# A change to a kernel

A Trainium2 kernel in Tile. Each change is traced through the code before it is run; then its result is given, and at the end why.

## The inputs

From the reference program:

~~~python
D_MODEL = 1024
BATCH = 1
SEQ = 1024
DEPTH = 2
CHUNK = 64
N_A_LAYERS = DEPTH // 2
N_B_LAYERS = DEPTH - N_A_LAYERS
GMLP_BLOCK = 128
GMLP_WIDTH = D_MODEL
GMLP_GROUPS = 8
GMLP_GROUP_DIM = GMLP_WIDTH // GMLP_GROUPS
N_HEADS = 16
HEAD_DIM = D_MODEL // N_HEADS
LEFT_CHUNKS = 8
BAND = (LEFT_CHUNKS + 1) * CHUNK
PAD = LEFT_CHUNKS * CHUNK
REL_CLIP = 128
REL_SIZE = 2 * REL_CLIP + 1
D_FF = ((8 * D_MODEL // 3 + 127) // 128) * 128
CONV_WIDTH = 3
EPS = 1e-6
NEG_INF = -1e30
kernel_name = "hybrid_gmlp_chunkattn_yoco_convffn"
_drawn_inputs = setup_inputs
def setup_inputs(seed: int = 0) -> dict:
    key = jax.random.key(seed)
    ks = jax.random.split(key, 20)
    nrm = lambda k, shape, s: jax.random.normal(k, shape, jnp.float32) * s
    gain = lambda k, shape: 1.0 + nrm(k, shape, 0.02)
    HD = N_HEADS * HEAD_DIM
    return {
        "x": nrm(ks[0], (BATCH, SEQ, D_MODEL), 1.0),
        "a_norm_g": gain(ks[1], (N_A_LAYERS, D_MODEL)),
        "a_w_in": nrm(ks[2], (N_A_LAYERS, D_MODEL, 2 * GMLP_WIDTH), D_MODEL ** -0.5),
        "a_v_norm_g": gain(ks[3], (N_A_LAYERS, GMLP_WIDTH)),
        "a_w_s": nrm(ks[4], (N_A_LAYERS, GMLP_GROUPS, GMLP_BLOCK, GMLP_BLOCK), GMLP_BLOCK ** -0.5),
        "a_b_s": 1.0 + nrm(ks[5], (N_A_LAYERS, GMLP_GROUPS, GMLP_BLOCK), 0.01),
        "a_w_out": nrm(ks[6], (N_A_LAYERS, GMLP_WIDTH, D_MODEL), GMLP_WIDTH ** -0.5),
        "kv_norm_g": gain(ks[7], (D_MODEL,)),
        "w_kv": nrm(ks[8], (D_MODEL, 2 * HD), D_MODEL ** -0.5),
        "b_norm_g": gain(ks[9], (N_B_LAYERS, D_MODEL)),
        "b_w_q": nrm(ks[10], (N_B_LAYERS, D_MODEL, HD), D_MODEL ** -0.5),
        "b_rel_bias": nrm(ks[11], (N_B_LAYERS, N_HEADS, REL_SIZE), 0.5),
        "b_w_o": nrm(ks[12], (N_B_LAYERS, HD, D_MODEL), HD ** -0.5),
        "f_norm_g": gain(ks[13], (DEPTH, D_MODEL)),
        "f_w_in": nrm(ks[14], (DEPTH, D_MODEL, 2 * D_FF), D_MODEL ** -0.5),
        "f_conv_w": nrm(ks[15], (DEPTH, CONV_WIDTH, 2 * D_FF), CONV_WIDTH ** -0.5),
        "f_conv_b": nrm(ks[16], (DEPTH, 2 * D_FF), 0.01),
        "f_w_down": nrm(ks[17], (DEPTH, D_FF, D_MODEL), D_FF ** -0.5),
        "final_norm_g": gain(ks[18], (D_MODEL,)),
    }
def setup_inputs(seed=0):
    import zlib
    import numpy as np
    out = dict(_drawn_inputs(seed))
    spreads = {}
    factors = {'a_norm_g': 2.825,
     'a_v_norm_g': 6.2,
     'a_b_s': 8.0,
     'kv_norm_g': 8.0,
     'b_norm_g': 8.0,
     'f_norm_g': 3.267,
     'f_conv_b': 6.822,
     'final_norm_g': 8.412,
     'b_rel_bias': 3.492}
    for name, (base, spread) in spreads.items():
        noise = np.random.default_rng([zlib.crc32(name.encode()), seed]).standard_normal(out[name].shape)
        drawn = base * np.exp(spread * noise) if base else spread * noise
        out[name] = __import__('jax').numpy.asarray(drawn.astype(out[name].dtype))
    for name, factor in factors.items():
        out[name] = (out[name] * factor).astype(out[name].dtype)
    return out
~~~

## The kernel

This version passes the check below. Parts that the changes do not touch are left out, as marked.

~~~python
from contextlib import ExitStack
import numpy as np
import concourse.bass as bass
import concourse.tile as tile
from concourse import mybir
from concourse._compat import with_exitstack
F32 = mybir.dt.float32
F32R = mybir.dt.float32r
AF = mybir.ActivationFunctionType
ALU = mybir.AluOpType
AX = mybir.AxisListType
PSUM = bass.MemoryType.PSUM
DRAM = bass.MemoryType.DRAM
P = 128
# ... lines 15 to 27 stand in the diff
C_CW = 48
C_CB = C_CW + 2 * 3 * 2 * NF
C_B256 = C_CB + 2 * 2 * NF
C_N = C_B256 + NH
def f32(ap):
    return ap.bitcast(F32)
@with_exitstack
def trunk(ctx: ExitStack, tc: tile.TileContext, x, a_win, a_wst, a_bs, a_wout, w_kv, w_q, w_o,
          f_win, f_wdown, bias, cst, consts, fgain, out):
    nc = tc.nc
    V, S, G = nc.vector, nc.scalar, nc.gpsimd
    ctx.enter_context(tc.manual_schedule(engines={mybir.EngineType.PE}))
    clock, pending, inside = [0.0], [], [False]
    def tick(n=H):
        clock[0] += max(n / 2400, 0.107) + 0.0025
        if inside[0]:
            return
        inside[0] = True
        while pending and pending[0][0] <= clock[0]:
            pending.pop(0)[2]()
        inside[0] = False
    def put_off(us, fn):
        pending.append((clock[0] + us, len(pending), fn))
        pending.sort(key=lambda e: e[0])
    def catch_up():
        while pending:
            pending.pop(0)[2]()
# ... lines 55 to 61 stand in the diff
        psum["ctx"] = ExitStack()
        psum["a"] = psum["ctx"].enter_context(tc.tile_pool(name="pj", bufs=bufs, space=PSUM, reuse_waits="tile"))
        psum["s"] = psum["ctx"].enter_context(tc.tile_pool(name="sm", bufs=4, space=PSUM, reuse_waits="tile"))
        psum["n"] = n
    def close_psum():
        psum["ctx"].close()
    def psA(name):
        return psum["a"].tile([P, psum["n"]], F32, tag="pj", name=name)
    def psS(name):
        return psum["s"].tile([P, H], F32, tag="sm", name=name)
# ... lines 72 to 80 left out
    G.memset(mhalf, -0.5)
    def col(c):
        return cc[:, c:c + 1]
    def split(hi, lo, src, eng=V):
        S.copy(hi, src)
        eng.tensor_tensor(lo, src, f32(hi), op=ALU.subtract)
    def mm3(ps, terms):
        n = len(terms)
        for i, (wh, wl, xh, xl) in enumerate(terms):
            nc.tensor.matmul(ps, wh, xh, start=i == 0, stop=False)
            tick(ps.shape[1])
            nc.tensor.matmul(ps, wl, xh, start=False, stop=False)
            tick(ps.shape[1])
# ... lines 94 to 100 stand in the diff
            G.tensor_tensor(raw, raw, cc[:, gain:gain + KD].unsqueeze(2).broadcast_to([P, KD, P]), op=ALU.mult)
        hi = pool.tile([P, KD, P], F32R, tag="whi", name="whi")
        lo = pool.tile([P, KD, P], F32R, tag="wlo", name="wlo")
        split(hi, lo, raw)
        return hi, lo
    def proj(ps, w, xs):
        for _ in products(ps, w, xs, range(KD), KD - 1):
            pass
    def products(ps, w, xs, ks, last):
        wh, wl = w
        n = ps.shape[1]
        for k in ks:
            while xs[k] is None:
                pending.pop(0)[2]()
            nc.tensor.matmul(ps, wh[:, k, :], xs[k][0], start=k == 0, stop=False)
            tick(n)
            yield
            nc.tensor.matmul(ps, wl[:, k, :], xs[k][0], start=False, stop=False)
            tick(n)
            yield
        for k in ks:
            nc.tensor.matmul(ps, wh[:, k, :], xs[k][1], start=False, stop=k == last)
            tick(n)
            yield
    class Halves:
        def __init__(self, tiles):
            self.tiles = [t.rearrange("p (k c) -> p k c", c=P) for t in tiles]
        def __getitem__(self, i):
            return self.tiles[i[1] // 4][i[0], i[1] % 4, i[2]]
    def load_w_y(src):
        raw = wr.tile([P, KD, P], F32, tag="raw", name="raw")
        nc.sync.dma_start(raw, src)
        ys = [new_y() for _ in range(2)]
        for i in range(2):
            split(*ys[i], raw.rearrange("p k c -> p (k c)")[:, halves[i]])
        return tuple(Halves(t) for t in zip(*ys))
    def rstd_of(ms, n, pool):
        v = pool.tile([P, NB], F32, tag="st", name="st")
        r = pool.tile([P, NB], F32, tag="st", name="st")
        V.tensor_scalar(v[:, :n], ms, EPS, None, op0=ALU.add)
        G.tensor_tensor(r[:, :n], v[:, :n], mhalf[:, :n], op=ALU.pow)
        return r
    def spread(r, pool):
        dg = pool.tile([P, 4, P], F32, tag="f", name="dg")
        V.tensor_tensor(dg, ident.unsqueeze(1).broadcast_to([P, 4, P]),
                        r[:, 0:4].unsqueeze(2).broadcast_to([P, 4, P]), op=ALU.mult)
        bc = psS("bc")
# ... lines 148 to 154 stand in the diff
            S.activation(a, h, AF.Square)
        else:
            sq = pool.tile([P, H], F32, tag="f", name="sq")[:, 0:h.shape[1]]
            S.activation(sq, h, AF.Square)
            (V if m % 2 else G).tensor_tensor(a, a, sq, op=ALU.add)
    def rstd_rows(acc, pool, n=4):
        pm = psS("pm")
        for i in range(n):
            for j in range(2):
                nc.tensor.matmul(pm[:, i:i + 1], acc[j][:, i * P:(i + 1) * P], mean1, start=j == 0, stop=j == 1)
        return rstd_of(pm[:, 0:n], n, pool)
    def new_y():
        return yp.tile([P, H], F32R, tag="yh", name="yh"), yp.tile([P, H], F32R, tag="yl", name="yl")
    def norm_tile(h, bc, k, gain, pool):
        y = pool.tile([P, H], F32, tag="f", name="y")
        if gain is None:
            V.tensor_tensor(y, h, bc, op=ALU.mult)
        else:
            V.scalar_tensor_tensor(y, h, col(gain + k), bc, op0=ALU.mult, op1=ALU.mult)
        yh, yl = new_y()
        split(yh, yl, y, V if k % 2 else G)
        return yh, yl
# ... lines 177 to 200 stand in the diff
        wsh = a1.tile([P, KD, P], F32R, name="wsh")
        wsl = a1.tile([P, KD, P], F32R, name="wsl")
        bsb = a1.tile([P, KD, P], F32, name="bsb")
        def load_x(t):
            hs = halves[t]
            st = a2.tile([P, 4], F32, tag="xst", name="xst")
            st2 = a2.tile([P, 4, 2], F32, tag="xst2", name="xst2")
            xs = []
            for i in range(4):
                x2 = []
                for j in range(2):
                    x2.append(a8.tile([P, H], F32, tag="x", name="xt"))
                xs.append(x2)
# ... lines 214 to 221 left out
            def part(k):
                hk = h[k][:, hs]
                yh, yl = ys[t][k] = new_y()
# ... lines 225 to 235 left out
        def first_rstd(r):
            rb = a2.tile([P, H], F32, tag="rb", name="rb")
            S.copy(rb, spread(r, npl))
            return rb
        def gate(ys, rb, w):
# ... lines 241 to 256 left out
            for g in range(KD):
# ... lines 258 to 266 left out
                put_off(2.2, lambda g=g, vT=vT: value(g, vT))
            gs = [None] * KD
            def spatial(g, u):
                vn = npl.tile([P, H], F32, tag="f", name="vn")
                V.tensor_tensor(vn.rearrange("p (n c) -> p n c", c=P), vs[g].rearrange("p (n c) -> p n c", c=P),
                                vr[0][:, 0:4].unsqueeze(2).broadcast_to([P, 4, P]), op=ALU.mult)
                vh = a2.tile([P, H], F32R, tag="vh", name="vh")
                vl = a2.tile([P, H], F32R, tag="vl", name="vl")
                split(vh, vl, vn)
                put_off(1.5 + 1.5 * (g == 0), lambda: mix(g, u, vh, vl))
            def mix(g, u, vh, vl):
                sp = psS("sp")
# ... lines 279 to 285 stand in the diff
                V.tensor_tensor(s, s, u, op=ALU.mult)
                gh = yp.tile([P, H], F32R, tag="yh", name="gh")
                gl = yp.tile([P, H], F32R, tag="yl", name="gl")
                split(gh, gl, s)
                gs[g] = (gh, gl)
            for g in range(KD):
                w = load_w(a_win[g])
                ps = psA("ups")
                proj(ps, w, ys)
                u = a2.tile([P, H], F32, tag="u", name="u")
                V.tensor_tensor(u, ps, rb[0], op=ALU.mult)
                S.activation(u, u, AF.Gelu_apprx_tanh)
                put_off(5.0 if g == 0 else 0, lambda g=g, u=u: spatial(g, u))
# ... lines 299 to 309 stand in the diff
        ys = [[None] * KD, [None] * KD]
        load, transpose, part, stats = load_x(0)
        rb0, rb1 = [], []
        with tc.manual_schedule(engines={mybir.EngineType.Activation, mybir.EngineType.DVE}):
            load(0)
            for k in range(4):
                transpose(k, psA("xT"))
            for k in range(4):
                part(k)
            w = load_w(a_win[KD])
# ... lines 320 to 326 left out
        def load_ws():
            wsf = wr.tile([P, KD, P], F32, tag="raw", name="wsf")
# ... lines 329 to 331 left out
            split(wsh, wsl, wsf)
        put_off(15, load_ws)
        gs = gate(ys[0], rb0, w)
        load, transpose, part, stats = load_x(1)
        load(0)
        load(1)
        catch_up()
        r1 = stats()
        for k in range(KD):
            put_off(2.0 * k, lambda k=k: (transpose(k, psS("xT")), part(k)))
        put_off(16, lambda: rb1.append(first_rstd(r1)))
        acc = out_a(0, gs)
# ... lines 344 to 453 stand in the diff
    h_ctx.close()
    LAST = KD - 1
    os_ = [[None] * KD, [None] * KD]
    rows = [(slice(0, 64), slice(64, P)), (slice(64, P), slice(0, 64))]
    def psO(name):
        return psum["a"].tile([P, H], F32, tag="po", name=name)
    def psP(name):
        return psum["a"].tile([P, H], F32, tag="pr", name=name)
    def load_o(k, t):
# ... lines 463 to 468 stand in the diff
        QE, QS, KM, KS = ([b1.tile([P, T], F32R, name=f"{n}{c}") for c in range(2)] for n in ("qe", "qs", "km", "ks"))
        VH, VL = ([b1.tile([P, NB, P], F32R, name=f"{n}{c}") for c in range(2)] for n in ("vh", "vl"))
        for c in range(2):
            own, oth = rows[c]
            for tl, off, tag in ((QE[c], P, "o"), (KM[c], P + T, "den")):
                for hs in halves:
                    e = b2.tile([P, H], F32, tag=tag, name="e")
                    nc.sync.dma_start(e[oth], consts[oth, off + hs.start:off + hs.stop])
                    S.copy(tl[oth, hs], e[oth])
            G.memset(f32(VH[c][:, :, oth]), 1.0)
            G.memset(f32(VL[c][:, :, oth]), 0.0)
        parts = {}
        def operand(p, what, w, t):
            hs = halves[t]
            if t == 0:
                if what == "v":
                    parts[p, what] = [b1.tile([P, NB, 64], F32R, tag=f"v{n}", name=f"v{n}") for n in ("hi", "lo")]
# ... lines 486 to 495 stand in the diff
            if what == "q":
                S.mul(hi[:, hs], ps, 0.125)
                V.scalar_tensor_tensor(lo[:, hs], ps, 0.125, f32(hi[:, hs]), op0=ALU.mult, op1=ALU.subtract)
            elif what == "k":
                S.copy(hi[:, hs], ps)
                V.tensor_tensor(lo[:, hs], ps, f32(hi[:, hs]), op=ALU.subtract)
            else:
                vT = b2.tile([P, H], F32, tag="vT", name="vT")
                S.copy(vT, ps)
                put_off(1.2, lambda: transpose_v(vT, t, hi, lo))
        def heads():
            order = [(p, what) for p in range(1, KD) for what in ("q", "k", "v")]
            w = weights(*order[0])
            for n, (p, what) in enumerate(order):
                nw = weights(*order[n + 1]) if n + 1 < len(order) else None
# ... lines 511 to 513 left out
        def transpose_v(vT, t, hi, lo):
# ... lines 515 to 519 left out
            for c, vh, vl in ((0, VH[0][:, ns, 0:64], VL[0][:, ns, 0:64]), (1, hi[:, ns, :], lo[:, ns, :])):
                src = ptv[:, :, rows[c][0]]
# ... lines 522 to 534 left out
        class Max:
            def __init__(self, hd):
                self.hd, self.c = hd, hd % 2
                self.bt = b2.tile([P, 512], F32, tag="bias", name="bias")
                nc.sync.dma_start(self.bt, bias[hd])
                self.ma = b2.tile([P, NB], F32, tag="ma", name="ma")
                self.mb = b2.tile([P, NB], F32, tag="mb", name="mb")
            def block(self, b):
                c, bt, ma, mb = self.c, self.bt, self.ma, self.mb
                q = QE[c][:, b * P:(b + 1) * P]
                n2 = 1 if b == 0 else 2
                k0 = max(b - 4, 0)
                ps = psS("mx")[:, 0:n2 * P]
                nc.tensor.matmul(ps, q, KM[c][:, (b + 1 - n2) * P:(b + 1) * P], start=True, stop=True)
                tick(ps.shape[1])
                junk = b1.tile([P, 2 * P], F32, tag="junk", name="junk")
                V.tensor_tensor_reduce(junk[:, :n2 * P], ps, bt[:, 512 - n2 * P:512], 1.0, -3e38, op0=ALU.add, op1=ALU.max,
                                       accum_out=mb[:, b:b + 1])
                if b >= 2:
                    ps = psS("mx")[:, 0:(b - 1 - k0) * P]
                    nc.tensor.matmul(ps, q, KM[c][:, k0 * P:(b - 1) * P], start=True, stop=True)
                    tick(ps.shape[1])
                    V.reduce_max(ma[:, b:b + 1], ps, axis=AX.X)
                if b == NB - 1:
                    V.scalar_tensor_tensor(mb[:, 2:], ma[:, 2:], col(C_B256 + self.hd), mb[:, 2:], op0=ALU.add, op1=ALU.max)
# ... lines 560 to 566 left out
        class Head:
            def __init__(self, hd, bt, done):
                self.hd, self.c, self.bt, self.done = hd, hd % 2, bt, done
                self.po = [None, None]
                self.p = {}
# ... lines 572 to 601 left out
            def value(self, kb):
# ... lines 603 to 605 left out
                for t, (a, b) in enumerate(((q0, min(lo_end, H)), (max(q0, H), lo_end))):
# ... lines 607 to 612 left out
                    last = kb == (NB - 1 if t else 3)
# ... lines 614 to 621 left out
        class Pair:
            def __init__(self, p):
                self.p = p
                self.o, self.den = [None, None], [None, None]
            def done(self, c, t, po):
# ... lines 627 to 635 left out
                V.reciprocal(den, den)
                V.tensor_tensor(o, o, den, op=ALU.mult)
                if p == LAST:
                    oh = yp.tile([P, H], F32R, tag="yh", name="oh")
                    ol = yp.tile([P, H], F32R, tag="yl", name="ol")
                    split(oh, ol, o)
                    os_[t][p] = (oh, ol)
                    return
                oh = b1.tile([P, H], F32R, tag="oh", name="oh")
                ol = b1.tile([P, H], F32R, tag="ol", name="ol")
# ... lines 646 to 661 stand in the diff
            put_off(4.0 + 0.6 * b, lambda b=b: mx.block(b))
        put_off(10.5, mx.row)
        fill = heads()
        while pending:
            next(fill)
        def output(todo):
            for m, w, bank in todo:
                ps = bank("wo")
                yield from products(ps, w, os_[0], range(LAST), None)
                outs.append((m, w, ps))
        outs, head, waiting = [], None, []
        blocks = {2: (0, 1), 3: (2, 3), 4: (4, 5), 5: (6,), 6: (7,)}
        for s in range(NH * NB):
# ... lines 675 to 696 left out
            waiting.append((head, i))
# ... lines 698 to 703 left out
            if hd + 1 < NH:
                if i == 1:
                    mx = Max(hd + 1)
                for b in blocks.get(i, ()):
                    mx.block(b)
            if len(waiting) > LAG:
                h0, b = waiting.pop(0)
                h0.value(b)
            for _ in range(n - n // 2):
                next(fill, None)
            if i == NB - 1 and mx:
                mx.row()
        for h0, b in waiting:
            h0.value(b)
        for _ in fill:
            pass
# ... lines 720 to 752 stand in the diff
        c0, nt = pieces[n].start, (pieces[n].stop - pieces[n].start) // P
        if not fg:
            for j in range(2):
                fg.append(yp.tile([P, H], F32, tag="yl", name="fg"))
                nc.scalar.dma_start(fg[j], fgain[halves[j]].partition_broadcast(P))
        def means():
            r = rstd_rows(acc, npl, nt)
            for i in range(nt):
                for j in range(2):
                    put_off(0.6 * (2 * i + j), lambda i=i, j=j: rows(r, i, j))
        def rows(r, i, j):
            ts = slice(c0 + i * P, c0 + (i + 1) * P)
            ps = psS("fin")
            for k in range(4):
                nc.tensor.transpose(ps[:, k * P:(k + 1) * P], h[j * 4 + k][:, ts], ident)
            o = yp.tile([P, H], F32, tag="yh", name="o")
# ... lines 769 to 775 stand in the diff
    return w.reshape(KD, P, -1, P).transpose(2, 1, 0, 3)
def _cols(v):
    return v.reshape(-1, P).T
def _constants():
    c = np.zeros((P, P + 2 * T), np.float32)
    c[:, :P] = np.eye(P, dtype=np.float32)
# ... lines 782 to 818 left out
def kernel(**inputs):
# ... lines 820 to 823 left out
    for name, a in arrays_of(inputs).items():
        a = np.ascontiguousarray(a)
        arrays[f"in_{name}"] = a
        args.append(nc.dram_tensor(f"in_{name}", a.shape, mybir.dt.from_np(a.dtype), kind="ExternalInput").ap())
    args.append(nc.dram_tensor("out_0", (T, D), F32, kind="ExternalOutput").ap())
# ... lines 829 to 832 left out
~~~

## The check

Each version is built for the chip and then run in the instruction-level simulator with its race detector on. The run must end, and the outputs must be finite and agree with the reference within bounds. A version can fail by a data race, a semaphore race, a deadlock, NaN or inf, wrong values, a read of memory that it has not written, or a refusal by the build. The simulator fills memory that was never written with NaN and refuses most reads of bytes that still belong to an earlier tile. Tile gives a tile its slot at its first write; tiles of one tag take their slots in the order in which the code first writes them, while other ready work may be reordered; a deadlock over slots is found when the kernel is built. The race detector takes semaphore waits and drains, with what follows from them, as order. Queue order serves between TensorE's matmuls and transposes, except in the row-tile case below; on another engine it does not order a compute instruction's write after an earlier compute instruction's read, whatever the distance. It also counts as data races, when nothing orders them, two engines on one PSUM bank and 32-partition quadrant, reads included; two matmuls from different row tiles of one tiling mode into one bank and quadrant; and two Pool instructions in which different Q7 cores both read or both write the same 16 partitions, the cores being counted from each operand's start partition. A wait on an engine's compute instruction covers its earlier compute instructions. Most reads of SBUF or PSUM bytes last written under another tensor's name are refused, padding included.

## Change 1, to the kernel above

~~~diff
--- before.py
+++ after.py
@@ -15,13 +15,13 @@
 T = 1024
 D = 1024
 H = 512
+Q = 256
 KD = D // P
 NB = T // P
 FF = 2816
 NF = FF // P
 NH = 16
 LAG = 2
-GROUP = 2
 EPS = 1e-6
 NEG = -1e30
 C_AG, C_VG, C_KVG, C_BG, C_FG = 0, 8, 16, 24, 32
@@ -55,7 +55,6 @@
     cp = ctx.enter_context(tc.tile_pool(name="cp", bufs=1))
     yp = ctx.enter_context(tc.tile_pool(name="yp", bufs=16))
     wr = ctx.enter_context(tc.tile_pool(name="wr", bufs=3))
-    wp = ctx.enter_context(tc.tile_pool(name="wp", bufs=2))
     dp = ctx.enter_context(tc.tile_pool(name="dp", bufs=1, space=DRAM))
     psum = {}
     def open_psum(n, bufs):
@@ -94,7 +93,9 @@
         for i, (wh, wl, xh, xl) in enumerate(terms):
             nc.tensor.matmul(ps, wh, xl, start=False, stop=i == n - 1)
             tick(ps.shape[1])
-    def load_w(src, gain=None, pool=wp):
+    wps = []
+    def load_w(src, gain=None, pool=None):
+        pool = pool or wps[-1]
         raw = wr.tile([P, KD, P], F32, tag="raw", name="raw")
         nc.sync.dma_start(raw, src)
         if gain is not None:
@@ -148,7 +149,7 @@
         nc.tensor.matmul(bc, ones, dg.rearrange("p a b -> p (a b)"), start=True, stop=True)
         return bc
     def new_acc(pool):
-        return [pool.tile([P, H], F32, tag="acc", name="acc", bufs=4) for _ in range(2)]
+        return [pool.tile([P, H], F32, tag="acc", name="acc", bufs=2) for _ in range(2)]
     def square_sum(acc, h, m, pool):
         a = acc[m % 2][:, 0:h.shape[1]]
         if m < 2:
@@ -177,24 +178,105 @@
     def new_h(pool):
         return [pool.tile([P, T], F32, name=f"h{k}") for k in range(KD)]
     halves = [slice(0, H), slice(H, T)]
-    def norm(h, acc, t, gain, ys):
+    def norm(h, r, t, ys):
+        bc = spread(r, npl)
+        def tile_k(k):
+            ys[t][k] = norm_tile(h[k][:, halves[t]], bc, k, None, npl)
+        for k in range(KD):
+            put_off(0.9 * k, lambda k=k: tile_k(k))
+    L, R = slice(0, Q), slice(Q, H)
+    class Right:
+        def __init__(self, h, t, gain, temp):
+            self.h, self.hs, self.gain, self.temp = h, halves[t], gain, temp
+            self.d, self.b, self.t = {}, {}, {}
+        def scale(self, r):
+            self.bc = npl.tile([P, H], F32, tag="bc", name="bc", bufs=1)
+            S.copy(self.bc, spread(r, npl))
+        def put(self, k, src, names, eng):
+            y = new_y()
+            split(*y, src, eng)
+            for n, c in zip(names, (L, R)):
+                self.d[n, k] = tuple(a[:, c] for a in y)
+        def first(self, k):
+            y = [self.temp(i) for i in range(2)]
+            for i in range(2):
+                V.scalar_tensor_tensor(y[i], self.h[k + 4 * i][:, self.hs], col(self.gain + k + 4 * i), self.bc,
+                                       op0=ALU.mult, op1=ALU.mult)
+            tb, t3 = self.temp(2), self.temp(3)
+            V.tensor_tensor(tb[:, L], y[0][:, R], y[0][:, L], op=ALU.subtract)
+            V.tensor_tensor(tb[:, R], y[1][:, R], tb[:, L], op=ALU.subtract)
+            G.tensor_tensor(t3[:, L], y[1][:, R], y[0][:, R], op=ALU.subtract)
+            G.tensor_tensor(t3[:, R], y[1][:, L], tb[:, R], op=ALU.subtract)
+            if k % 2 == 0:
+                self.b[k // 2] = new_y()
+            b = tuple(a[:, R if k % 2 else L] for a in self.b[k // 2])
+            split(*b, y[0][:, L])
+            self.d["B11", k] = b
+            self.put(k, tb, ("T1", "T2"), V)
+            self.t[k] = y[1], t3
+        def second(self, k):
+            y1, t3 = self.t.pop(k)
+            self.put(k, y1, ("B21", "B22"), V)
+            self.put(k, t3, ("T3", "T4"), G if k % 2 else V)
+        def get(self, name, k):
+            while (name, k) not in self.d:
+                pending.pop(0)[2]()
+            return self.d[name, k]
+    def left(src, pool):
+        raw = []
+        for a in src:
+            raw.append(wr.tile([P, KD, P], F32, tag="raw", name="raw"))
+            nc.sync.dma_start(raw[-1], a)
+        (a11, a12), (a21, a22) = ([a.rearrange("p k c -> p (k c)")[:, hs] for hs in halves] for a in raw)
+        d = {}
+        def new(x, y, op):
+            r = pool.tile([P, H], F32, tag="s", name="s", bufs=3)
+            G.tensor_tensor(r, x, y, op=op)
+            return r
+        def put(name, src, eng=V):
+            hi, lo = (pool.tile([P, H], F32R, tag=n, name=n, bufs=8) for n in ("uh", "ul"))
+            split(hi, lo, src, eng)
+            d[name] = tuple(a.rearrange("p (k c) -> p k c", c=P) for a in (hi, lo))
+        s1 = new(a21, a22, ALU.add)
+        put("A11", a11)
+        s2 = new(s1, a11, ALU.subtract)
+        put("S2", s2)
+        put("S1", s1)
+        s3 = new(a11, a21, ALU.subtract)
+        put("A12", a12)
+        s4 = new(a12, s2, ALU.subtract)
+        put("S3", s3)
+        put("A22", a22, G)
+        put("S4", s4, G)
+        return d
+    def block(ps, a, right, name, start=True):
+        wh, wl = a
+        y = [right.get(name, k) for k in range(4)]
+        for k in range(4):
+            nc.tensor.matmul(ps, wh[:, k, :], y[k][0], start=start and k == 0, stop=False, skip_group_check=True)
+            tick(Q)
+            nc.tensor.matmul(ps, wl[:, k, :], y[k][0], start=False, stop=False, skip_group_check=True)
+            tick(Q)
+        for k in range(4):
+            nc.tensor.matmul(ps, wh[:, k, :], y[k][1], start=False, stop=k == 3, skip_group_check=True)
+            tick(Q)
+    def ahead(h, acc, gain, temp):
+        right, rs = Right(h, 0, gain, temp), []
         def means():
-            r = rstd_rows(acc, npl)
-            def scale():
-                bc = spread(r, npl)
-                def tile_k(k):
-                    ys[t][k] = norm_tile(h[k][:, halves[t]], bc, k, gain, npl)
-                for k in range(KD):
-                    put_off(0.9 * k, lambda k=k: tile_k(k))
-            put_off(2.5, scale)
+            rs.append(rstd_rows(acc, npl))
+            put_off(2.5, lambda: right.scale(rs[0]))
+            for k in range(4):
+                put_off(3.5 + 2.5 * k, lambda k=k: right.first(k))
         put_off(3.5, means)
+        return right, rs
     h_ctx = ExitStack()
     hp = h_ctx.enter_context(tc.tile_pool(name="hp", bufs=1, reuse_waits="tile"))
     npool_ctx = ExitStack()
     npl = npool_ctx.enter_context(tc.tile_pool(name="npl", bufs=4, reuse_waits="tile"))
     h = new_h(hp)
     open_psum(H, 4)
-    ysf = [[None] * KD, [None] * KD]
+    wp_ctx = ExitStack()
+    wps.append(wp_ctx.enter_context(tc.tile_pool(name="wp", bufs=2, reuse_waits="tile")))
     with tc.tile_pool(name="a1", bufs=1, reuse_waits="tile") as a1, \
             tc.tile_pool(name="a2", bufs=2, reuse_waits="tile") as a2, \
             tc.tile_pool(name="a8", bufs=8, reuse_waits="tile") as a8:
@@ -279,7 +361,7 @@
                 for i in range(4):
                     c = slice(i * P, (i + 1) * P)
                     mm3(sp[:, c], [(vh[:, c], vl[:, c], wsh[:, g, :], wsl[:, g, :])])
-                s = npl.tile([P, H], F32, tag="s", name="s", bufs=2)
+                s = a2.tile([P, H], F32, tag="s", name="s")
                 V.scalar_tensor_tensor(s.rearrange("p (n c) -> p n c", c=P), sp.rearrange("p (n c) -> p n c", c=P),
                                        col(C_VG + g), bsb[:, g, :].unsqueeze(1).broadcast_to([P, 4, P]),
                                        op0=ALU.mult, op1=ALU.add)
@@ -299,11 +381,12 @@
             return gs
         def out_a(t, gs):
             hs = halves[t]
-            acc = new_acc(npl)
             for m in range(KD):
                 w = load_w(a_wout[m])
                 ps = psA("ops")
                 proj(ps, w, gs)
+                if m == 0:
+                    acc = new_acc(npl)
                 V.tensor_tensor(h[m][:, hs], ps, h[m][:, hs], op=ALU.add)
                 square_sum(acc, h[m][:, hs], m, npl)
             return acc
@@ -344,110 +427,159 @@
         catch_up()
         gs = gate(ys[1], rb1, None)
         catch_up()
-        norm(h, acc, 0, C_FG, ysf)
+        right, rs = ahead(h, acc, C_FG, lambda i: a8.tile([P, H], F32, tag="v", name="t") if i % 2 else
+                          npl.tile([P, H], F32, tag="f", name="t"))
         acc = out_a(1, gs)
-        norm(h, acc, 1, C_FG, ysf)
+        put_off(3.5, lambda: rs.append(rstd_rows(acc, npl)))
+        for k in range(4):
+            right.second(k)
+    wp_ctx.close()
     close_psum()
-    open_psum(T, 2)
-    def ffn(l, h, ys, pieces, after):
-        with tc.tile_pool(name=f"f3_{l}", bufs=3, reuse_waits="tile") as f3:
-            def up(j):
-                cs = [part * NF + j for part in range(2)]
-                ps = [psA("aps") for _ in cs]
-                ws = [load_w(f_win[l, c]) for c in cs]
-                a = [f3.tile([P, T], F32, tag="a", name="a") for part in range(2)]
-                if j < NF - 1:
-                    gh, gl, dh, dl = (f3.tile([P, T], F32R, tag=n, name=n) for n in ("gh", "gl", "dh", "dl"))
-                    g2, d2 = ([(a[:, hs], b[:, hs]) for hs in halves] for a, b in ((gh, gl), (dh, dl)))
+    open_psum(H, 4)
+    def ffn(l, h, right, rs, pieces, after):
+        NP = NF // 2
+        with tc.tile_pool(name=f"f1_{l}", bufs=1, reuse_waits="tile") as f1, \
+                tc.tile_pool(name=f"f2_{l}", bufs=2, reuse_waits="tile") as f2, \
+                tc.tile_pool(name=f"f4_{l}", bufs=4, reuse_waits="tile") as f4:
+            carry = f1.tile([P, 2 * NF, 2], F32, name="carry")
+            G.memset(carry, 0.0)
+            order = [(t, q, part) for t in range(2) for q in range(NP) for part in range(2)]
+            def weights(u):
+                t, q, part = order[u]
+                c = part * NF + 2 * q
+                return left([f_win[l, c], f_win[l, c + 1]], f4)
+            def conv(c, C):
+                a = f4.tile([P, H], F32, tag="a", name="a")
+                cw = C_CW + (l * 3) * 2 * NF + c
+                S.activation(a, C[:, 2:], AF.Identity, bias=col(C_CB + l * 2 * NF + c), scale=col(cw + 2 * 2 * NF))
+                for d in (1, 2):
+                    V.scalar_tensor_tensor(a, C[:, 2 - d:2 - d + H], col(cw + (2 - d) * 2 * NF), a, op0=ALU.mult, op1=ALU.add)
+                return a
+            def new_c(c):
+                C = f2.tile([P, H + 2], F32, tag=f"c{c % 2}", name="c")
+                G.tensor_copy(C[:, 0:2], carry[:, c, :])
+                return C
+            def keep(c, C):
+                G.tensor_copy(carry[:, c, :], C[:, H:])
+            groups = {}
+            def down_w(q):
+                d = [[None, None], [None, None]]
+                for j in range(2):
+                    raw = wr.tile([P, D], F32, tag="raw", name="draw")
+                    nc.sync.dma_start(raw, f_wdown[l, (2 * q + j) * P:(2 * q + j + 1) * P, :])
+                    for i in range(2):
+                        d[j][i] = tuple(f4.tile([P, H], F32R, tag=n, name=n) for n in ("dh", "dl"))
+                        split(*d[j][i], raw[:, halves[i]], G if i else V)
+                return d
+            def down(t, q, m, c0=0, c1=H):
+                gs, ds = groups[t, q]
+                ps = psS("dps")[:, 0:c1 - c0]
+                ms = slice(m % 4 * P, (m % 4 + 1) * P)
+                mm3(ps, [tuple(a[:, ms] for a in ds[j][m // 4]) + tuple(a[:, c0:c1] for a in gs[j]) for j in range(2)])
+                hm = h[m][:, t * H + c0:t * H + c1]
+                V.tensor_tensor(hm, ps, hm, op=ALU.add)
+                return hm
+            late = []
+            def finish():
+                while late:
+                    late.pop(0)()
+            def unit(u, w, right, chunks):
+                t, q, part = order[u]
+                chunks = list(chunks)
+                def chunk():
+                    if chunks:
+                        down(*chunks.pop(0))
+                cs = [part * NF + 2 * q + i for i in range(2)]
+                C = [new_c(c) for c in cs]
+                x, y = psA("x")[:, L], psA("y")[:, L]
+                block(x, w["A11"], right, "B11")
+                p1, u2, u3 = (f1.tile([P, Q], F32, tag=n, name=n) for n in ("p1", "u2", "u3"))
+                S.copy(p1, x)
+                block(y, w["S2"], right, "T2")
+                V.tensor_tensor(u2, y, p1, op=ALU.add)
+                finish()
+                z = psA("z")[:, L]
+                block(z, w["S1"], right, "T1")
+                chunk()
+                block(x, w["A12"], right, "B21", start=False)
+                S.copy(C[0][:, 2:2 + Q], x)
+                block(y, w["S3"], right, "T3", start=False)
+                V.tensor_tensor(u3, y, p1, op=ALU.add)
+                V.tensor_tensor(C[1][:, 2 + Q:], z, u3, op=ALU.add)
+                chunk()
+                chunk()
+                v = psA("v")[:, L]
+                block(v, w["A22"], right, "T4")
+                V.tensor_tensor(C[1][:, 2:2 + Q], v, u3, op=ALU.add)
+                chunk()
+                def last():
+                    block(z, w["S4"], right, "B22", start=False)
+                    V.tensor_tensor(C[0][:, 2 + Q:], z, u2, op=ALU.add)
+                    if t == 0:
+                        for c, a in zip(cs, C):
+                            keep(c, a)
+                    convs[part] = [conv(c, a) for c, a in zip(cs, C)]
+                    if part == 1:
+                        gs = []
+                        for i, (a, b) in enumerate(zip(*convs)):
+                            S.activation(b, b, AF.Silu)
+                            V.tensor_tensor(a, a, b, op=ALU.mult)
+                            g = new_y() if i else tuple(f2.tile([P, H], F32R, tag=n, name=n) for n in ("gh", "gl"))
+                            split(*g, a, G)
+                            gs.append(g)
+                        groups[t, q] = gs, down_w(q)
+                late.append(last)
+            convs = [None, None]
+            w = weights(0)
+            for u, (t, q, part) in enumerate(order):
+                if part == 0:
+                    chunks = [(t, q - 2, m) for m in range(4, 8)] if q >= 2 else []
                 else:
-                    g2, d2 = [None] * 2, [None] * 2
-                def conv(part, t0, t1):
-                    cw = C_CW + (l * 3) * 2 * NF + cs[part]
-                    p_, a_ = ps[part], a[part]
-                    S.activation(a_[:, t0:t1], p_[:, t0:t1], AF.Identity, bias=col(C_CB + l * 2 * NF + cs[part]),
-                                 scale=col(cw + 2 * 2 * NF))
-                    for d in (1, 2):
-                        b = max(t0, d)
-                        V.scalar_tensor_tensor(a_[:, b:t1], p_[:, b - d:t1 - d], col(cw + (2 - d) * 2 * NF), a_[:, b:t1],
-                                               op0=ALU.mult, op1=ALU.add)
-                def gated(t0, t1):
-                    hs = slice(t0, t1)
-                    S.activation(a[1][:, hs], a[1][:, hs], AF.Silu)
-                    V.tensor_tensor(a[0][:, hs], a[0][:, hs], a[1][:, hs], op=ALU.mult)
-                    if j == NF - 1:
-                        g2[t0 // H] = new_y()
-                        split(*g2[t0 // H], a[0][:, hs])
-                    else:
-                        split(gh[:, hs], gl[:, hs], a[0][:, hs])
-                def load_d():
-                    raw = wr.tile([P, D], F32, tag="raw", name="draw")
-                    nc.sync.dma_start(raw, f_wdown[l, j * P:(j + 1) * P, :])
-                    if j < NF - 1:
-                        split(dh, dl, raw)
-                    else:
-                        for i in range(2):
-                            d2[i] = new_y()
-                            split(*d2[i], raw[:, halves[i]])
-                if j in (0, NF - 1):
-                    for t in range(2):
-                        if t == 1 and j == NF - 1:
-                            load_d()
-                        for part in range(2):
-                            proj(ps[part][:, halves[t]], ws[part], ys[t])
-                            conv(part, t * H, t * H + H)
-                        gated(t * H, t * H + H)
-                else:
-                    for part in range(2):
-                        for t in range(2):
-                            proj(ps[part][:, halves[t]], ws[part], ys[t])
-                        conv(part, 0, T)
-                    gated(0, T)
-                if j < NF - 1:
-                    load_d()
-                return d2, g2
-            def down(group, m, hs):
-                ps = psS("dps")[:, 0:hs.stop - hs.start]
-                ms = slice(m % 4 * P, (m % 4 + 1) * P)
-                t = hs.start // H
-                ts = slice(hs.start - t * H, hs.stop - t * H)
-                mm3(ps, [tuple(d[:, ms] for d in d2[m // 4]) + tuple(g[:, ts] for g in g2[t]) for d2, g2 in group])
-                V.tensor_tensor(h[m][:, hs], ps, h[m][:, hs], op=ALU.add)
-            group, ready = [], None
-            for j in range(NF):
-                group.append(up(j))
-                if j == NF - 1:
-                    group = ready + group
-                elif ready and j < NF - 2:
+                    chunks = [(t, q - 1, m) for m in range(4)] if 1 <= q < NP - 1 else []
+                nw = weights(u + 1) if u + 1 < len(order) else None
+                unit(u, w, right, chunks)
+                w = nw
+                if (q, part) != (NP - 1, 1):
+                    continue
+                down(t, q - 1, 0)
+                finish()
+                if t == 0:
+                    right = Right(h, 1, C_FG + l * KD, lambda i: f4.tile([P, H], F32, tag="a", name="t") if i % 2 else
+                                  npl.tile([P, H], F32, tag="f", name="t"))
+                    right.scale(rs[1])
+                    for k in range(4):
+                        put_off(3.0 * k, lambda k=k, r=right: (r.first(k), r.second(k)))
+                for m in range(1, KD):
+                    down(t, q - 1, m)
+                for n, hs in enumerate(pieces):
+                    if hs.start // H != t:
+                        continue
+                    acc = new_acc(npl)
                     for m in range(KD):
-                        for hs in halves:
-                            down(ready, m, hs)
-                    ready = None
-                if len(group) == GROUP and j < NF - 1:
-                    group, ready = [], group
-            for n, hs in enumerate(pieces):
-                acc = new_acc(npl)
-                for m in range(KD):
-                    down(group, m, hs)
-                    square_sum(acc, h[m][:, hs], m, npl)
-                after(n, acc)
-    ysb = [[None] * KD, [None] * KD]
-    ffn(0, h, ysf, halves, lambda t, acc: norm(h, acc, t, None, ysb))
-    ys = ysb
+                        square_sum(acc, down(t, q, m, hs.start - t * H, hs.stop - t * H), m, npl)
+                    after(n, acc)
+    def weights(p, what, pool=None):
+        return load_w(w_q[p] if what == "q" else w_kv[p + (KD if what == "v" else 0)],
+                      C_BG if what == "q" else C_KVG, pool)
+    rb = []
+    def before_b(n, acc):
+        put_off(3.5, lambda: rb.append(rstd_rows(acc, npl)))
+        if n == 1:
+            catch_up()
+    ffn(0, h, right, rs, halves, before_b)
+    ys = [[None] * KD, [None] * KD]
     hsave = dp.tile([KD, P, T], F32, name="hsave")
     osave = dp.tile([2, KD, P, T], F32, name="osave")
-    def weights(p, what, pool=wp):
-        return load_w(w_q[p] if what == "q" else w_kv[p + (KD if what == "v" else 0)],
-                      C_BG if what == "q" else C_KVG, pool)
-    wv_ctx = ExitStack()
-    w2 = {"q": weights(0, "q"), "k": weights(0, "k"),
-          "v": weights(0, "v", wv_ctx.enter_context(tc.tile_pool(name="wv", bufs=1, reuse_waits="tile")))}
-    ps2, psv = psA("qk"), psA("v")
-    ps2 = {"q": ps2[:, 0:H], "k": ps2[:, H:T], "v": psv[:, 0:H]}
-    for what in "qkv":
-        proj(ps2[what], w2[what], ys[0])
-    proj(psv[:, H:T], w2["v"], ys[1])
-    wv_ctx.close()
-    catch_up()
+    with tc.tile_pool(name="wv", bufs=3, reuse_waits="tile") as wv:
+        ps2 = {}
+        w2 = {what: weights(0, what, wv) for what in "qkv"}
+        for t in range(2):
+            put_off(2.5 * t, lambda t=t: norm(h, rb[t], t, ys))
+        for t in range(2):
+            for what in "qkv":
+                ps2[what, t] = psA(what) if t == 0 or what == "q" else psS(what)
+                proj(ps2[what, t], w2[what], ys[t])
+        catch_up()
     for k in range(KD):
         nc.scalar.dma_start(hsave[k], h[k])
     npool_ctx.close()
@@ -463,6 +595,8 @@
         os_[t][k] = oh, ol = new_y()
         nc.sync.dma_start(f32(oh), osave[0, k, :, halves[t]])
         nc.sync.dma_start(f32(ol), osave[1, k, :, halves[t]])
+    wp_ctx = ExitStack()
+    wps.append(wp_ctx.enter_context(tc.tile_pool(name="wp", bufs=2, reuse_waits="tile")))
     with tc.tile_pool(name="b1", bufs=1, reuse_waits="tile") as b1, \
             tc.tile_pool(name="b2", bufs=2, reuse_waits="tile") as b2, \
             tc.tile_pool(name="b3", bufs=3, reuse_waits="tile") as b3:
@@ -486,10 +620,8 @@
                 else:
                     parts[p, what] = [b2.tile([P, T], F32R, tag=f"t{n}", name=f"t{n}") for n in ("hi", "lo")]
             hi, lo = parts[p, what]
-            if p == t == 0:
-                ps = ps2[what]
-            elif p == 0 and what == "v":
-                ps = psv[:, H:T]
+            if p == 0:
+                ps = ps2[what, t]
             else:
                 ps = psP("qkv")
                 yield from products(ps, w, ys[t], range(KD), LAST)
@@ -646,16 +778,13 @@
                 split(oh, ol, o)
                 nc.sync.dma_start(osave[0, p, :, halves[t]], f32(oh))
                 nc.sync.dma_start(osave[1, p, :, halves[t]], f32(ol))
-        def first(what, t):
-            for _ in operand(0, what, w2[what], t):
-                pass
-        for what, t in (("q", 0), ("k", 0), ("v", 0), ("v", 1)):
-            first(what, t)
+        for what in "qkv":
+            for t in range(2):
+                for _ in operand(0, what, None, t):
+                    pass
         catch_up()
         close_psum()
         open_psum(H, 2)
-        first("q", 1)
-        first("k", 1)
         stage(0)
         mx = Max(0)
         for b in range(NB):
@@ -720,33 +849,51 @@
         for _ in output(todo[3:]):
             pass
         catch_up()
+    wp_ctx.close()
     hp = ctx.enter_context(tc.tile_pool(name="hp2", bufs=1, reuse_waits="tile"))
     npl = ctx.enter_context(tc.tile_pool(name="npl2", bufs=4, reuse_waits="tile"))
     h = new_h(hp)
     for k in range(KD):
         nc.scalar.dma_start(h[k], hsave[k])
-    ys = [[None] * KD, [None] * KD]
-    with tc.tile_pool(name="wo", bufs=KD - 2, reuse_waits="tile") as wop:
-        ws = [w for _, w, _ in outs] + [load_w(w_o[m], pool=wop) for m in range(6, KD)]
-        for t in range(2):
-            acc = new_acc(npl)
-            for m in range(KD):
-                if t == 0 and m < len(outs):
-                    ps = outs[m][2]
-                    for _ in products(ps, ws[m], os_[0], [LAST], LAST):
-                        pass
-                    if m == 5:
-                        for k in range(LAST):
-                            load_o(k, 1)
-                        ws[2:6] = [load_w(w_o[i], pool=wop) for i in range(2, 6)]
-                else:
-                    ps = psP("wo")
-                    proj(ps, ws[m], os_[t])
-                V.tensor_tensor(h[m][:, halves[t]], ps, h[m][:, halves[t]], op=ALU.add)
-                square_sum(acc, h[m][:, halves[t]], m, npl)
-            norm(h, acc, t, C_FG + KD, ys)
+    with tc.tile_pool(name="wo", bufs=6, reuse_waits="tile") as wop, \
+            tc.tile_pool(name="w4", bufs=8, reuse_waits="tile") as w4:
+        first = {m: (w, ps) for m, w, ps in outs}
+        ws = {}
+        def residual(t, i, m, ps, acc):
+            hm = h[m][:, halves[t]]
+            V.tensor_tensor(hm, ps, hm, op=ALU.add)
+            square_sum(acc, hm, i, npl)
+        acc = new_acc(npl)
+        for i, m in enumerate((2, 3, 4, 5, 0, 1)):
+            if i < 4:
+                ws[(0, 1, 6, 7)[i]] = load_w(w_o[(0, 1, 6, 7)[i]], pool=wop)
+            w, ps = first[m]
+            for _ in products(ps, w if i < 4 else ws[m], os_[0], [LAST], LAST):
+                pass
+            residual(0, i, m, ps, acc)
+            if i == 3:
+                for k in range(LAST):
+                    load_o(k, 1)
+        for i, m in enumerate((6, 7)):
+            ps = psP("wo")
+            proj(ps, ws[m], os_[0])
+            residual(0, 6 + i, m, ps, acc)
+        right, rs = ahead(h, acc, C_FG + KD, lambda i: w4.tile([P, H], F32, tag="v", name="t") if i % 2 else
+                          npl.tile([P, H], F32, tag="f", name="t"))
+        order = (0, 1, 6, 7, 2, 3, 4, 5)
+        for i, m in enumerate(order):
+            if i < 4:
+                ws[order[4 + i]] = load_w(w_o[order[4 + i]], pool=wop)
+            ps = psP("wo")
+            proj(ps, ws[m], os_[1])
+            if i == 0:
+                acc = new_acc(npl)
+            residual(1, i, m, ps, acc)
+        put_off(3.5, lambda: rs.append(rstd_rows(acc, npl)))
+        for k in range(4):
+            right.second(k)
     close_psum()
-    open_psum(T, 2)
+    open_psum(H, 4)
     pieces = [slice(0, H), slice(H, H + 2 * P), slice(H + 2 * P, T)]
     fg = []
     def final(n, acc):
@@ -769,7 +916,7 @@
             V.scalar_tensor_tensor(o, ps, r[:, i:i + 1], fg[j], op0=ALU.mult, op1=ALU.mult)
             nc.sync.dma_start(out[ts, halves[j]], o)
         put_off(3.5, means)
-    ffn(1, h, ys, pieces, final)
+    ffn(1, h, right, rs, pieces, final)
     catch_up()
     close_psum()
 def _pack(w):
~~~

### Trace

1. Diff in order:
   - `Q = 256` is added; `GROUP` goes; pool `wp` becomes a scoped stack `wps`.
   - `acc` goes from `bufs=4` to `bufs=2`.
   - `norm` takes a ready `r`.
   - New `Right`, `left`, `block` and `ahead` touch yp tags `yh`/`yl`, npl `f`/`bc`, f4 tags `s`/`uh`/`ul`, and PSUM.
   - Tile `s` moves from npl to a2; `out_a` makes `acc` after the first projection.
   - `ffn` is rewritten: seven block products, pools f1/f2/f4, `carry`, delayed `last`, and both time halves one after the other.
   - Block B's first q, k and v now come from `ps2[what, t]`.
   - The w_o stage is reordered, with pools wo and w4.
   - The second ffn opens PSUM as 4+4 banks and still calls `final`.

2. Is the algebra right? With two output tiles as rows and contraction halves k 0-3 and 4-7, `left` gives S1=A21+A22, S2=S1-A11, S3=A11-A21, S4=A12-S2. `first` gives T1=B12-B11, T2=B22-T1, T3=B22-B12, and "T4"=B21-T2. Then x=A11B11+A12B21=C11. `u2`=P1+S2T2 and `u3`=u2+S3T3. C22=S1T1+u3, C21=A22(B21-T2)+u3, and C12=S1T1+S4B22+u2. These are the right sums with the right signs.

3. Does accumulation resume properly? `block(x, w["A12"], right, "B21", start=False)` follows a closed and read group. The Trainium skill's PSUM page says bits stay set until the next first matmul in that bank and quadrant, and that a synchronised read in mid-group is allowed. Each of x, y, z and v is a [P, 512] fp32 tile, a 2 KiB bank to itself, so nobody clears another's bits. This holds.

4. PSUM slots: `open_psum(H, 4)` gives 4 + 4 = 8 banks. Unit u writes x, y, z, v. Unit u+1 writes x and y, runs `finish()` on the old z, and only then writes a new z. The old x, y and v are free by then. No cycle arises.

5. Does `acc` with two slots block? `ahead` puts `means` off by 3.5 us. The first projection of `out_a(1)` is 24 matmuls of 512 columns, about 5.2 us, so the means matmuls are issued before the new `acc` is written. Closed.

6. Are `right.second(k)` inputs there? `first(3)` is due about 14.5 us after `ahead`, and `out_a(1)` takes about 41 us. The held temps are 2 per k, 8 in all, against 8 slots of a8 tag `v`. That fits exactly.

7. SBUF in ffn, bytes per partition:
   - yp 65536, wr 12288, hp 32768
   - npl 8192+4096+2048+128=14464
   - f1 352+3072=3424
   - f2 about 8320+8192=16512
   - f4 6144+32768+8192+16384=63488

   The sum is 208480. The constants add about 2.7 KB (cc is 416 columns), giving about 211.2 KB against about 212,800. The constants' allocations are partly unprinted, but the visible sizes fit.

8. Slots of `dh`/`dl`: four each. `down_w(q)` is issued inside unit (q+1, part 0), before chunks (q-1, 4..7) read the old ones. The new writes wait for those PE reads. The reads need only operands already made and a psS bank, so PE proceeds and the slots come free.

9. Slots of `yh`/`yl`, 16 each (`yp`, `bufs=16`). A `Right` holds for its whole half:
   - B11 packed in pairs: 2 tiles
   - T1/T2: 4 tiles
   - B21/B22: 4 tiles
   - T3/T4: 4 tiles

   That is 14 of each tag. `g = new_y() if i else ...` adds one per q. g for q is made in `finish()` of unit (q+1, part 0), while g for q-1 is still needed by chunks 4..7, so two are live. The total is 14+2=16, exactly full.

10. First ffn, t=0 to t=1: the last reads of the old Right are over after `finish()`. g for q=9 and q=10 are live, and the new Right takes 14, so 16. `before_b` takes no yp tile. In t=1 the middle trips again hold 14+2. Closed for layer 0.

11. Second ffn: does `final` take yp tiles? `pieces[0]` is `slice(0, H)`, so `hs.start // H == 0` and `after(0, acc)` runs at the end of t=0. It executes `fg.append(yp.tile([P, H], F32, tag="yl", name="fg"))` twice, each followed by its DMA write. `if not fg` makes them once. `rows` reads `fg[j]` for pieces 1 and 2 also, which come after all of t=1. So two `yl` slots are held from the end of t=0 to the kernel's tail.

12. Count `yl` there. The new Right is due at 3.0*k, so up to 9 us. The downs before `after` last about 7*1.3+8*1.3 = 19.5 us, so its 14 `yl` tiles precede fg. Groups 9 and 10 are released by their downs. 14+2 = 16, full, before t=1 has produced any g.

13. t=1, q=0, part 1: `last` runs in the `finish()` of unit (q=1, part 0) and calls `new_y()`, then `split(*g, a, G)`. The `yh` half gets a slot. The `yl` half would be the 17th.

14. Can a holder release first? The Right's `yl` tiles (B11, T1/T2, B21/B22, T3/T4 low parts) are read by `block` in every unit up to q=10, part 1. fg is read by `rows` after t=1. PE is in manual order, and `down(1, 0, m)` in unit (q=1, part 1) reads `gs[1]`, whose low part is that unwritten tile. The later blocks that would free Right's slots sit behind this matmul. So the write of gl waits for a slot, the slot waits for later PE blocks, and those wait behind the matmul reading gl. The cycle does not depend on which Right tile was written before fg, since all 16 holders precede gl in the tag's order.

15. Remaining places. The final `o` tiles use `yh`, whose count during t=1 is 14+2 plus a transient o, tight but secondary. In the w_o stage the three groups of `ws` loads read known indices: 0, 1, 6, 7, then 2, 3, 4, 5. GpSimd operands in `first`, `left` and `new_c` are all SBUF, so legal.

16. Weighing: the block products and PSUM reuse hold up. The `yl` tag is over-committed by the early fg allocation in the second ffn, on every schedule. The forecast is a slot deadlock found while the kernel is built, before any value is computed.

Verdict before the run: it deadlocks (chance of passing: 4 in 100).

### Result

The version deadlocked.

~~~text
DeadlockException: Deadlock detected!
Tile yl_23062 (needed by I-23064, InstTensorTensor from kernel.py::85) is waiting for a slot of tag 'yl' (without tag= or offset=, a tile's tag is its name) of pool 'yp' (bufs=16); all of that tag's slots are held by fg_22597, fg_22599, yl_22368, yl_22372, yl_22376, yl_22380, yl_22413, yl_22417, yl_22421, yl_22453, yl_22457, yl_22461, yl_22465, yl_22499, yl_22503, yl_22507.
Tile c_23575 (needed by I-23576, InstTensorCopy from kernel.py::460) is waiting for a slot of tag 'c0' of pool 'f2_1' (bufs=2); all of that tag's slots are held by c_23179, c_23361.
Tile c_23577 (needed by I-23578, InstTensorCopy from kernel.py::460) is waiting for a slot of tag 'c1' of pool 'f2_1' (bufs=2); all of that tag's slots are held by c_23181, c_23363.
Tile uh_23167 (needed by I-23169, InstTensorCopy from kernel.py::84) is waiting for a slot of tag 'uh' (without tag= or offset=, a tile's tag is its name) of pool 'f4_1' (bufs=8); all of that tag's slots are held by uh_22979, uh_22985, uh_22989, uh_22993, uh_23145, uh_23151, uh_23155, uh_23161.
Tile draw_23429 (needed by I-23430, InstDMACopy from kernel.py::469) is waiting for a slot of tag 'raw' of pool 'wr' (bufs=3); all of that tag's slots are held by raw_23141, raw_23321, raw_23323.
Tile s_23331 (needed by I-23332, InstTensorTensor from kernel.py::234) is waiting for a slot of tag 's' (without tag= or offset=, a tile's tag is its name) of pool 'f4_1' (bufs=3); all of that tag's slots are held by s_23159, s_23165, s_23325.
If the tiles on a line above must be live at the same time, raise bufs= for their tag or give some of them another tag.
  line 976, in kernel: with tile.TileContext(nc, schedule_with_timeline_sim=True) as tc:
~~~

## Trying a fix

Steps 11 to 14 found this fault. The message's `yl_23062` waits in `yp` behind `fg_22597`, `fg_22599` and 14 `yl` tiles. A repair can keep `fg` out of `yl`; `npl` tag `f` has four equal slots and costs no space.

~~~diff
--- before.py
+++ after.py
@@ -901,5 +901,5 @@
         if not fg:
             for j in range(2):
-                fg.append(yp.tile([P, H], F32, tag="yl", name="fg"))
+                fg.append(npl.tile([P, H], F32, tag="f", name="fg"))
                 nc.scalar.dma_start(fg[j], fgain[halves[j]].partition_broadcast(P))
         def means():
~~~

The second half's peak in `yl` becomes 14 plus 2, exactly 16, as in the first `ffn`. `fg` holds two of the four `f` slots to the end. The temporaries of `first` need two at a time, and `square_sum` can run on the two that remain. SBUF does not grow. The risks are the tight `yh` tag with its transient `o` tiles, and values or races that the build failure hid; these are smaller than the evidence for the slot cure. Chance of passing: 82 in 100.

The patched version passed the check.

The run confirms that the slot deadlock is gone and that the check finds nothing behind it; the patched version was not run on a chip. The patch cures the fault for the check, with the early call of `final` and the whole restructured `ffn` kept. It gives up two of the four `f` slots of `npl` from the first `final` to the tail, so `square_sum` has fewer buffers to run ahead with.

## Why change 1 failed

The rule is that a tile keeps its slot until its last access, for the `yl` slots here its last reader. A later tile of the tag can never be written when every slot is held by an earlier tile whose last reader stands behind the later tile's reader in the fixed PE order, or, as for `fg`, needs PE work that stands behind it. It follows from the message and from `manual_schedule` on PE. In the kernel before the change, `after(n, acc)` came only after every `up(j)` had read `ys`, so the same `fg` lines met `yl` slots that the normalised tiles no longer needed.

On a chip. The build stops while the instructions are being ordered, so no program exists and nothing reaches a chip.

The trace in hindsight. Steps 9 and 11 to 14 decided it, and their count holds.

Step 15 is false twice. "three groups of `ws` loads": two loading loops are printed, 0, 1, 6, 7 and 2, 3, 4, 5. "14+2 plus a transient o": the first piece's `o` tiles are due 3.5 to 7.7 us after `final`, while a unit takes 84 matmuls, about 9.2 us. No t=1 group exists then, so the count is 14 plus `o`. The patched version leaves `o` in `yh` and passes.

Step 7's constants rested partly on unprinted lines.

To carry over. When a restructured loop calls an unchanged callback earlier, count the tiles the callback keeps until the tail against the tag's slots, together with everything the remaining passes of the loop hold.
